# A change to a kernel

A Trainium2 kernel in raw Bass. Each change is traced through the code before it is run; then its result is given, and at the end why.

## The inputs

From the reference program:

~~~python
D_MODEL = 1024
BATCH = 1
SEQ = 512
DEPTH = 1
N_MIXERS = 2
D_FF = 4 * D_MODEL
EPS = 1e-6
GLA_HEADS = 4
GLA_DK = D_MODEL // 2
GLA_DV = D_MODEL
GLA_HEAD_K = GLA_DK // GLA_HEADS
GLA_HEAD_V = GLA_DV // GLA_HEADS
GLA_GATE_RANK = 16
GLA_GATE_NORM = 16.0
GLA_CHUNK = 64
GLA_IN = 2 * GLA_DK + 2 * GLA_DV + GLA_GATE_RANK
FOX_HEADS = 16
FOX_HEAD_DIM = D_MODEL // FOX_HEADS
FOX_BLOCK = 128
FOX_IN = 3 * D_MODEL + FOX_HEADS + D_MODEL
GDN_HEAD_K = 128
GDN_HEAD_V = 128
GDN_HEADS = D_MODEL // GDN_HEAD_V
GDN_CONV = 4
GDN_CHUNK = 64
GDN_QK_DIM = GDN_HEADS * GDN_HEAD_K
GDN_V_DIM = GDN_HEADS * GDN_HEAD_V
GDN_CONV_DIM = 2 * GDN_QK_DIM + GDN_V_DIM
ATT_HEAD_DIM = 128
ATT_HEADS = D_MODEL // ATT_HEAD_DIM
ATT_KV_HEADS = 2
ATT_Q_DIM = ATT_HEADS * ATT_HEAD_DIM
ATT_KV_DIM = ATT_KV_HEADS * ATT_HEAD_DIM
IDX_HEADS = 8
IDX_DIM = 64
TOPK_MAX = 256
Q_BLOCK = 128
ROPE_THETA = 500000.0
ROPE_FRACTION = 4
D_FF_2 = 4 * D_MODEL
_drawn_inputs = setup_inputs
def setup_inputs(seed=0):
    out = dict(first_inputs(seed))
    for name, value in second_inputs(seed + 1).items():
        if name != "x":
            out[name + "_2"] = value
    return out
def setup_inputs(seed=0):
    import zlib
    import numpy as np
    out = dict(_drawn_inputs(seed))
    spreads = {}
    factors = {'norm_mix_g_2': 3.689,
     'gdn_norm_g_2': 7.784,
     'q_norm_g_2': 8.0,
     'k_norm_g_2': 8.0,
     'norm_mlp_g_2': 11.252}
    for name, (base, spread) in spreads.items():
        noise = np.random.default_rng([zlib.crc32(name.encode()), seed]).standard_normal(out[name].shape)
        drawn = base * np.exp(spread * noise) if base else spread * noise
        out[name] = __import__('jax').numpy.asarray(drawn.astype(out[name].dtype))
    for name, factor in factors.items():
        out[name] = (out[name] * factor).astype(out[name].dtype)
    return out
~~~

## The kernel

This version passes the check below. Parts that the changes do not touch are left out, as marked.

~~~python
from contextlib import ExitStack
import numpy as np
import concourse.bass as bass
from concourse import mybir
F32 = mybir.dt.float32
F32R = mybir.dt.float32r
U32 = mybir.dt.uint32
ALU = mybir.AluOpType
ACT = mybir.ActivationFunctionType
AX = mybir.AxisListType
P = 128
SEQ, D, DFF = 512, 1024, 4096
# ... lines 13 to 18 left out
GLA_H, GLA_K, GLA_V = 4, 128, 256
GLA_RANK = 16
GLA_GATE_NORM = 16.0
# ... lines 22 to 38 left out
NOT_CAUSAL = -3.0e38
# ... lines 40 to 75 left out
def build(nc, t, out, const_square, const_wide, gb_rows):
    with ExitStack() as ctx:
# ... lines 78 to 83 left out
        def sems(names, reuse=False):
            got = []
            for name in names.split():
                s[name] = cleared.pop() if reuse and cleared else sem(name)
                got.append(s[name])
            return got
# ... lines 90 to 119 left out
        arena = sb("arena", [P, 22528])
        at = [0]
        def take(*shape):
            n = int(np.prod(shape))
            v = arena[:, at[0]:at[0] + n]
            at[0] += n
            assert at[0] <= 22400, at[0]
            if len(shape) == 2:
                v = v.rearrange("p (a b) -> p a b", a=shape[0])
            if len(shape) == 3:
                v = v.rearrange("p (a b c) -> p a b c", a=shape[0], b=shape[1])
            return v
# ... lines 132 to 145 left out
        sems("piece_in w_hi_ready w_ready phase_done x_in x_in1 x_in2 x_in3 params_in consts_in out_done")
# ... lines 147 to 150 left out
        class Panel:
            def __init__(self, base, per, h, u):
                self.par = (base + u) % 2
                self.n = base + u + per * h
                self.k = (base + u - self.par) // 2 + (per // 2) * h
                self.key = (base, per, h, u)
            def next(self):
                base, per, h, u = self.key
                return Panel(base, per, h, u + 1)
# ... lines 160 to 173 left out
        def dve_split(dve, q):
            dve.wait_ge(s["w_hi_ready"], q.n + 1)
            dve.tensor_tensor(w_lo[q.par][:], raw[q.par][:], w_hi[q.par][:].bitcast(F32),
                              ALU.subtract).then_inc(s["w_ready"], 1)
# ... lines 178 to 195 left out
        N_GLA = 1
        N_WO0 = N_GLA + 6 * GLA_H
# ... lines 198 to 217 left out
        sems("memsets h_ready")
        start_sems = sems("mix_in x_t x_s x_a par_t par_s n_sq n_t n_ln n_r n_bc n_ss n_r0 n_hi")
        N_Q0 = Panel(N_GLA, 12, 0, 0)
# ... lines 221 to 314 left out
        def act_start(act):
# ... lines 316 to 323 left out
            def high(k):
                act.wait_ge(s["x_t"], k + 1)
                act.activation(h_hi[:, k], b[k % 6][:], ACT.Copy, scale=gains[:, k:k + 1]).then_inc(s["n_hi"], 1)
# ... lines 327 to 351 left out
            act.wait_ge(s["memsets"], 2)
            act.activation(r_col, sq_sum, ACT.Ln, scale=1.0 / D, bias=eps[:]).then_inc(s["n_ln"], 1)
            act.wait_ge(s["n_ln"], 1)
            act.activation(r_col, r_col, ACT.Exp, scale=-0.5).then_inc(s["n_r"], 1)
            act.wait_ge(s["par_t"], 2)
            act.copy(gains[:, KT:N_GAIN], b[2][:, KT:N_GAIN]).then_inc(s["par_s"], 1)
            act.wait_ge(s["par_t"], 3)
            act.copy(conv_w[:], b[3][:, 0:CONV * 24]).then_inc(s["par_s"], 1)
            act_split(act, Panel(N_GLA, 12, 0, 2))
            for k in range(5, KT):
                keep_x(k)
            act.wait_ge(s["n_ss"], 1)
            act.copy(r_0, b[4][:]).then_inc(s["n_r0"], 1)
        def dve_start(dve):
            dve.sem_inc(s["w_ready"], 2)
            dve.sem_inc(bank_free[0], 1)
            dve.sem_inc(bank_free[1], 1)
            dve.memset(ones[:], 1.0).then_inc(s["memsets"], 1)
            dve.memset(eps[:], EPS).then_inc(s["memsets"], 1)
            q = Panel(N_GK, 0, 0, 0)
            dve.wait_ge(s["w_hi_ready"], 1)
            dve.tensor_tensor(w_lo[q.par][:, :, 0:GLA_RANK], raw[q.par][:, :, 0:GLA_RANK],
                              w_hi[q.par][:, :, 0:GLA_RANK].bitcast(F32), ALU.subtract).then_inc(s["w_ready"], 1)
            def low(k):
                dve.wait_ge(s["n_hi"], k + 1)
                dve.scalar_tensor_tensor(h_lo[:, k], b[k % 6][:], gains[:, k:k + 1], h_hi[:, k].bitcast(F32),
                                         ALU.mult, ALU.subtract).then_inc(s["h_ready"], 1)
            def keep_x(k):
                dve.tensor_copy(x[:, k], b[k][:]).then_inc(s["x_s"], 1)
            low(0)
            low(1)
            keep_x(0)
            keep_x(1)
            low(2)
            low(3)
            keep_x(2)
            keep_x(3)
            low(4)
            low(5)
            dve_split(dve, N_Q0)
            low(6)
            low(7)
            dve_split(dve, N_Q0.next())
            dve.wait_ge(mm_done[q.par], 2)
            dve.tensor_copy(gk_low[0:GLA_RANK, :], g_bank[q.par][0:GLA_RANK, :]).then_inc(s["gkl"], 1)
            dve.wait_ge(s["gkl"], 1)
            dve.sem_inc(bank_free[q.par], 1)
            dve.wait_ge(s["n_sq"], 2 * TT)
            dve.tensor_tensor(sq_sum, sq_cols[:, 0], sq_cols[:, 1], ALU.add).then_inc(s["n_t"], 1)
            dve.wait_ge(s["n_r"], 1)
            dve.tensor_copy(tiles(r_wide), r_col.unsqueeze(2).broadcast_to([P, TT, P])).then_inc(s["n_bc"], 1)
            dve.wait_ge(s["par_s"], 3)
            dve.tensor_scalar(gains[:, G_ON:G_ON + 3], gains[:, G_ON:G_ON + 3], 0.5, None, ALU.mult).then_inc(s["memsets"], 1)
            dve_split(dve, Panel(N_GLA, 12, 0, 2))
        def pe_norm(pe):
            pe.wait_ge(s["n_bc"], 1)
            pe.wait_ge(s["x_a"], 1)
            for tt in range(TT):
                last = pe.matmul(b[4][:, tt * P:(tt + 1) * P], r_wide[:, tt * P:(tt + 1) * P], ident[:], start=True, stop=True)
            last.then_inc(s["n_ss"], 1)
        at[0] = keep_at = 6 * SEQ
        keep = take(SEQ)
        gk_up = take(512)
        gk_low = take(SEQ)
        b_all = take(GLA_H, SEQ)
        head_in = take(6, SEQ)
        own, at[0] = at[0], 0
        head_in = [head_in, take(6, SEQ)]
        assert at[0] <= keep_at
        at[0] = own
        v_tok = take(TT, GLA_V)
        arg = take(2, SEQ)
        ex = take(2, SEQ)
        mlev = take(2, SEQ)
        sm = take(2, SEQ)
        a_t, a_p = take(TT, P), take(TT, CHUNK)
        gt, gm = [mlev[:, 0], mlev[:, 1], sm[:, 0], sm[:, 1]], [arg[:, 0], arg[:, 1], ex[:, 0], ex[:, 1]]
        eb, qe, kd = take(SEQ), take(SEQ), take(SEQ)
        kd_tok = take(TT, P)
        state = take(TT, GLA_V)
# ... lines 432 to 440 stand in the diff
            return b[2 + c // 2][:, (c % 2) * GLA_V:(c % 2 + 1) * GLA_V]
        def sp_gla(sp):
            sp.dma_start(gk_up[0:GLA_RANK, :], t["l0_w_gk_up"]).then_inc(s["gk_in"], 16)
            sp.dma_start(keep, const_wide[4]).then_inc(s["gk_in"], 16)
            w = rows(t["l0_w_in"])
            def head(h, first):
                starts = [GLA_Q0 + P * h, GLA_K0 + P * h, GLA_V0 + 2 * P * h, GLA_V0 + P + 2 * P * h,
                          GLA_R0 + 2 * P * h, GLA_R0 + P + 2 * P * h]
                for u, c in enumerate(starts):
                    if u >= first:
                        load(sp, Panel(N_GLA, 6, h, u), [(w[:, :, bass.ds(c, P)], 0)])
                    if first and u == 1:
                        sp_consts(sp)
            head(0, 1)
            with sp.Fori(1, GLA_H) as h:
                head(h, 0)
        def pe_gates(pe):
            q = N_Q0.next()
            pe_eighth(pe, q, 0)
            pe_eighth(pe, q, 1)
            pe_norm(pe)
            for k in range(2, 6):
                pe_eighth(pe, q, k)
            pe.wait_ge(s["gk_in"], 32)
            pe.wait_ge(s["gkl"], 2)
            pe.wait_ge(s["par_s"], 3)
            pe.wait_ge(s["x_a"], 4)
            for h in range(GLA_H):
                pe.matmul(b[h][:], gk_up[0:GLA_RANK, h * P:(h + 1) * P], gk_low[0:GLA_RANK, :],
                          start=True, stop=True).then_inc(s["gk_ps"], 1)
            pe_eighth(pe, q, 6)
            pe_eighth(pe, q, 7)
        def act_gates(act):
            def sizes(h):
                act.wait_ge(s["gk_ps"], h + 1)
                act.activation(gt[h], b[h][:], ACT.Abs, bias=gains[:, G_BGK + h:G_BGK + h + 1]).then_inc(s["ga"], 1)
            def logs(h):
                act.wait_ge(s["ga"], h + 1)
                act.activation(gt[h], gt[h], ACT.Exp, scale=-1.0).then_inc(s["ge"], 1)
                act.wait_ge(s["ge"], h + 1)
                act.activation(gt[h], gt[h], ACT.Ln, bias=1.0).then_inc(s["gl"], 1)
            act.wait_ge(s["par_s"], 2)
            sizes(0)
            sizes(1)
            logs(0)
            act_split(act, Panel(N_GLA, 12, 0, 3))
            logs(1)
            sizes(2)
            sizes(3)
            logs(2)
            logs(3)
            act_split(act, Panel(N_GLA, 12, 0, 4))
        def dve_gates(dve, evac, exponent):
            def least(h):
                dve.wait_ge(s["ga"], h + 1)
                dve.tensor_scalar(gm[h], b[h][:], gains[:, G_BGK + h:G_BGK + h + 1], 0.0,
                                  ALU.add, ALU.min).then_inc(s["gm"], 1)
            def sums(h):
                dve.wait_ge(s["gm"], h + 1)
                dve.wait_ge(s["gl"], h + 1)
# ... lines 501 to 508 stand in the diff
            dve.wait_ge(s["gk_in"], 32)
            least(0)
            least(1)
# ... lines 512 to 527 stand in the diff
        NL = GL + 1
        def halves(ap, n=TT):
            return ap.rearrange("p (t i) -> p t i", t=n)
        def gla_heads(eng, body):
            with eng.Fori(0, GLA_H // 2 - 1) as hp2:
                body(hp2, 0, True)
                body(hp2, 1, True)
            body(GLA_H // 2 - 1, 0, True)
            body(GLA_H // 2 - 1, 1, False)
        def pe_part(pe, q, i):
            pe_eighth(pe, q, 2 * i)
            pe_eighth(pe, q, 2 * i + 1)
        def pe_blocks(pe, bk, left, right):
            for tt in range(TT):
                for c in range(2):
                    last = pe.matmul(bk[part_of(c), tt * CHUNK:(tt + 1) * CHUNK], left[:, chunk(tt, c)],
                                     right[:, chunk(tt, c)], start=True, stop=True, skip_group_check=True)
            return last
        def pe_gla(pe):
            for u in (2, 3):
                pe_panel(pe, Panel(N_GLA, 12, 0, u), h_hi, h_lo)
            def body(hp2, e, front):
                h = 2 * hp2 + e
                qf, kf, vf = head_in[e][:, 0], head_in[e][:, 1], head_in[e][:, 2:4]
                def part(*js):
                    done = 2 * (GLA_H - 1)
                    for j in js:
                        if front or j < 8:
                            pe_part(pe, Panel(N_GLA, 12, hp2, 6 * e + 4 + j // 4), j % 4)
                        elif j < 8 + 2 * done:
                            if j == 8:
                                pe.wait_ge(s["gla_done"], GLA_H)
                            pe_eighth(pe, Panel(N_WO0, 0, 0, (j - 8) // done), (j - 8) % done, m_hi, m_lo)
                pe.wait_ge(s["q_in"], h + 1)
                pe.wait_ge(s["k_in"], h + 1)
                last = pe_blocks(pe, b[0], kf, qf)
                last.then_inc(s["slev"], 1)
                part(0, 1, 2)
                pe.wait_ge(s["oln"], h + 1)
                for xh in range(2):
                    pe.wait_ge(s["v_in"], 2 * h + xh + 1)
                    for tt in range(TT):
                        last = pe.transpose(b[4 + xh][:, tt * P:(tt + 1) * P], vf[:, xh, tt * P:(tt + 1) * P], ident[:])
                    last.then_inc(s["vt_ps"], 1)
                for lv in range(GL):
                    pe.wait_ge(s["mlev_r"], GL * h + lv + 1)
                    if lv >= 1:
                        pe.wait_ge(s["at_r"] if lv == 1 else s["sm_r"], NL * h + 1 if lv == 1 else GL * h + lv - 1)
                    m = mlev[:, lv % 2]
                    if lv < LEVELS:
                        last = pe_blocks(pe, b[(lv + 1) % 2], m, m)
                    else:
                        for tt in range(TT):
                            last = pe.matmul(b[(lv + 1) % 2][part_of(0), tt * CHUNK:(tt + 1) * CHUNK], m[:, chunk(tt, 0)],
                                             m[:, chunk(tt, 1)], start=True, stop=True, skip_group_check=True)
                    last.then_inc(s["slev"], 1)
                    part(*range(2 * lv + 3, 2 * lv + 5 - (lv == LEVELS - 1)) if lv < LEVELS else (14,))
                pe.wait_ge(s["kd_r"], h + 1)
                pe.wait_ge(s["y1"], 2 * h + 2)
                for tt in range(TT):
                    c = slice(tt * P, (tt + 1) * P)
                    last = pe.transpose(b[2][:, c], kd[:, c], ident[:])
                last.then_inc(s["kdt_ps"], 1)
                part(15)
                pe.wait_ge(s["kdt_sb"], h + 1)
                pe.wait_ge(s["vt_sb"], 2 * h + 2)
                for c in range(TT - 1):
                    last = pe.matmul(u_at(c), kd_tok[:, c, :], v_tok[:, c, :], start=True, stop=True)
                last.then_inc(s["u_ps"], 1)
                part(16, 17, 18, 19)
                pe.wait_ge(s["at_r"], NL * (h + 1))
                pe.wait_ge(s["sm_r"], GL * (h + 1))
                pe.wait_ge(s["st_r"], (TT - 1) * (h + 1))
                pe.wait_ge(s["qe_r"], h + 1)
                for xh in range(2):
                    vc = slice(xh * P, (xh + 1) * P)
                    for tt in range(TT):
                        pe.matmul(b[2 + xh][:, tt * P:(tt + 1) * P], v_tok[:, tt, vc], a_t[:, tt, :],
                                  start=True, stop=False, skip_group_check=True)
                        if tt:
                            cc = slice(P * tt, P * (tt + 1))
                            last = pe.matmul(b[2 + xh][:, cc], state[:, tt, vc], qe[:, cc],
                                             start=False, stop=True, skip_group_check=True)
                    last.then_inc(s["o_ps"], 1)
                part(20, 21)
                pe.wait_ge(s["osum"], h + 1)
                pe.matmul(b[4][:], ones[:], osq[:, 0], start=True, stop=True).then_inc(s["on_ps"], 1)
                part(22, 23)
            gla_heads(pe, body)
        def act_gla(act):
            def gate(g, e, u):
                act.wait_ge(s["z_in"], 2 * g + u - 3)
                act.activation(tgate[:, u - 4], head_in[e][:, u], ACT.Tanh, scale=0.5).then_inc(s["tg"], 1)
            def decay(g, i):
                act.wait_ge(s["arg_r"], NL * g + i + 1)
                act.activation(arg[:, i % 2], arg[:, i % 2], ACT.Abs).then_inc(s["ab_r"], 1)
                act.wait_ge(s["ab_r"], NL * g + i + 1)
                if i == 2:
# ... lines 626 to 636 stand in the diff
            act.sem_inc(s["oln"], 1)
            def body(hp2, e, front):
                h = 2 * hp2 + e
                yb = head_in[e][:, 2:4]
                def q(u):
                    return Panel(N_GLA, 12, hp2, 6 * e + u)
                act_split(act, q(5))
                decay(h, 2)
                decay(h, 3)
                for xh in range(2):
                    act.wait_ge(s["vt_ps"], 2 * h + xh + 1)
                    act.copy(v_tok[:, :, xh * P:(xh + 1) * P], tiles(b[4 + xh][:])).then_inc(s["vt_sb"], 1)
                act_split(act, q(6))
                gate(h, e, 4)
                decay(h, 4)
                decay(h, 5)
                act_split(act, q(7))
                gate(h, e, 5)
                decay(h, 6)
                decay(h, 7)
                if front:
                    act_split(act, q(8))
                act.wait_ge(s["kdt_ps"], h + 1)
                act.copy(kd_tok, tiles(b[2][:])).then_inc(s["kdt_sb"], 1)
                if front:
                    act_split(act, q(9))
                    act_split(act, q(10))
                for xh in range(2):
                    act.wait_ge(s["o_ps"], 2 * h + xh + 1)
                    act.activation(osq[:, xh], b[2 + xh][:], ACT.Square).then_inc(s["osq_r"], 1)
                log_tables(act)
                act.wait_ge(s["on_ps"], h + 1)
                act.activation(rb, b[4][:], ACT.Ln, scale=1.0 / GLA_V, bias=eps[:]).then_inc(s["oln"], 1)
                act.wait_ge(s["oln"], h + 2)
                act.activation(rb, rb, ACT.Exp, scale=-0.5).then_inc(s["or_r"], 1)
                if front:
                    tanh_tables(act)
                    decay(h + 1, 0)
                    decay(h + 1, 1)
                    to_start(h + 1)
                for xh in range(2):
                    act.wait_ge(s["y2"], 2 * h + xh + 1)
                    act.copy(m_hi[:, bass.ds(2 * h + xh, 1)].rearrange("p a t -> p (a t)"), yb[:, xh]).then_inc(s["y_hi"], 1)
            gla_heads(act, body)
        def dve_gla(dve):
            def evac(g, e, u, q):
                dst = head_in[e % 2][:, u]
                wait_panel(dve, q)
                if u == 0:
                    dve.scalar_tensor_tensor(dst, g_bank[q.par][:], GLA_K ** -0.5, r_0, ALU.mult, ALU.mult).then_inc(s["q_in"], 1)
                    dve.wait_ge(s["q_in"], g + 1)
                elif u == 1:
                    dve.tensor_tensor(dst, g_bank[q.par][:], r_0, ALU.mult).then_inc(s["k_in"], 1)
                    dve.wait_ge(s["k_in"], g + 1)
                elif u < 4:
                    dve.tensor_tensor(dst, g_bank[q.par][:], r_0, ALU.mult).then_inc(s["v_in"], 1)
                    dve.wait_ge(s["v_in"], 2 * g + u - 1)
                else:
                    dve.tensor_tensor(dst, g_bank[q.par][:], r_0, ALU.mult).then_inc(s["z_in"], 1)
                    dve.wait_ge(s["z_in"], 2 * g + u - 3)
                dve.sem_inc(bank_free[q.par], 1)
            def gated(g, e, u):
                dst = head_in[e][:, u]
                dve.wait_ge(s["tg"], 2 * g + u - 3)
                dve.scalar_tensor_tensor(dst, tgate[:, u - 4], 1.0, dst, ALU.add, ALU.mult).then_inc(s["zg"], 1)
            def exponent(g, i):
                bh = b_all[:, bass.ds(g, 1)].rearrange("p a t -> p (a t)")
                w, c = (P, P - 1) if i == 0 else (1 << i, (1 << i) // 2 - 1)
                v = bh.rearrange("p (c t) -> p c t", t=w)
                if i >= 2:
                    dve.wait_ge(s["ex_r"], NL * g + i - 1)
                dve.tensor_tensor(arg[:, i % 2].rearrange("p (c t) -> p c t", t=w), v,
                                  v[:, :, c:c + 1].broadcast_to([P, SEQ // w, w]), ALU.subtract).then_inc(s["arg_r"], 1)
            dve_gates(dve, evac, exponent)
            def body(hp2, e, front):
                h = 2 * hp2 + e
                gate, yb = head_in[e][:, 4:6], head_in[e][:, 2:4]
                def q(u):
                    return Panel(N_GLA, 12, hp2, 6 * e + u)
                exponent(h, 2)
                dve.wait_ge(s["slev"], NL * h + 1)
                dve.tensor_tensor(a_p, halves(b[0][:, 0:TT * CHUNK]), half_mask(0), ALU.mult).then_inc(s["at_r"], 1)
                dve_split(dve, q(5))
                for lv in range(GL):
                    if lv + 3 <= GL:
                        exponent(h, lv + 3)
# ... lines 723 to 738 left out
                    if lv % 2 == 0 and (front or lv < 4):
                        dve_split(dve, q(6 + lv // 2))
                    if lv == 1 or lv == 3:
                        evac(h, e, 4 + lv // 2, q(4 + lv // 2))
                    if lv == 2 or lv == 4:
                        gated(h, e, 3 + lv // 2)
                    if lv == 5 and front:
                        evac(h + 1, e + 1, 0, q(6))
                if front:
                    evac(h + 1, e + 1, 1, q(7))
                    dve_split(dve, q(9))
                for c in range(TT - 1):
                    dve.wait_ge(s["u_ps"], h + 1)
                    u = u_at(c)
                    if c == 0:
                        dve.wait_ge(s["eb_r"], h + 1)
                        dve.tensor_copy(state[:, 1], u).then_inc(s["st_r"], 1)
                    else:
                        dve.wait_ge(s["st_r"], (TT - 1) * h + c)
                        e1 = P * (c + 1) - 1
                        dve.scalar_tensor_tensor(state[:, c + 1], state[:, c], eb[:, e1:e1 + 1], u,
                                                 ALU.mult, ALU.add).then_inc(s["st_r"], 1)
                if front:
                    evac(h + 1, e + 1, 2, q(8))
                    dve_split(dve, q(10))
# ... lines 764 to 769 left out
                if front:
                    exponent(h + 1, 0)
                    exponent(h + 1, 1)
# ... lines 773 to 776 left out
                if front:
                    evac(h + 1, e + 1, 3, q(9))
                for xh in range(2):
                    dve.wait_ge(s["y_hi"], 2 * h + xh + 1)
                    i = bass.ds(2 * h + xh, 1)
# ... lines 782 to 787 left out
        def pool_gla(pool):
            with pool.Fori(0, GLA_H // 2) as hp2:
                for e in range(2):
# ... lines 791 to 798 left out
                    pool.wait_ge(s["ex_r"], NL * h + 1)
                    pool.tensor_tensor(kd, kf, ex[:, 0], ALU.mult).then_inc(s["kd_r"], 1)
                    for lv in range(GL):
                        w = 1 << lv
                        pool.wait_ge(s["ex_r"], NL * h + lv + 2)
# ... lines 804 to 807 left out
                        ev = ex[:, (lv + 1) % 2]
# ... lines 809 to 812 left out
                    pool.wait_ge(s["eb_r"], h + 1)
                    pool.tensor_tensor(qe, qf, eb, ALU.mult).then_inc(s["qe_r"], 1)
        sems("w_hi xt_ps xt_sb tok_sq tok_r")
# ... lines 816 to 819 left out
        def sp_panels(sp, base, w):
            with sp.Fori(0, KT // 2) as m:
                for u in range(2):
                    load(sp, Panel(base, 2, m, u), [(w[:, :, bass.ds(2 * P * m + P * u, P)], 0)])
# ... lines 824 to 842 left out
        def act_wout(act, base, i, gain):
            for k in range(KT):
# ... lines 845 to 848 left out
                act.activation(lay_in[i][0][:, k], x[:, k], ACT.Copy, scale=gains[:, gain + k:gain + k + 1]).then_inc(s["w_hi"], 1)
# ... lines 850 to 866 left out
        def dve_wout(dve, base, i, gain):
            for k in range(KT):
# ... lines 869 to 871 left out
                if k < KT - 1:
                    dve_split(dve, q.next().next())
# ... lines 874 to 876 left out
                if i == 0 and 2 <= k <= 5:
                    for done in (gla_sems + gate_sems + start_sems)[k - 2::4]:
                        dve.sem_clear(done)
        sems("w2_in0 w2_in1 w2_hi w2_lo w2_t hid_sq hid_s hid_hi hid_lo tile_done half_done sum_r "
# ... lines 881 to 1036 left out
        def dve_mlp(dve, base, i):
# ... lines 1038 to 1059 left out
            for g in range(GROUPS):
                n = GROUPS * i + g
                for j in range(KT):
                    q, u, e = up_panel(base, g, j), j // 2, j % 2
                    z = QT * n + u
                    if g == 0 and j == 0:
                        dve_split(dve, q.next())
# ... lines 1067 to 1075 left out
                    if not (i == 1 and g == GROUPS - 1 and j >= KT - 2):
                        dve_split(dve, q.next().next())
# ... lines 1078 to 1159 left out
        def act_back_high(act, k):
# ... lines 1161 to 1163 left out
            act.activation(h_hi[:, f], b[BACK[k]][:], ACT.Copy, scale=both[:, f:f + 1]).then_inc(s["f_hi"], 1)
# ... lines 1165 to 1201 left out
        def act_two_norms(act):
            act.wait_ge(s["f_t"], 1)
            act.activation(rf_col, two_sum[:, 0], ACT.Ln, scale=1.0 / D, bias=eps[:]).then_inc(s["f_ln"], 1)
            act.wait_ge(s["f_ln"], 1)
            act.activation(rf_col, rf_col, ACT.Exp, scale=-0.5).then_inc(s["f_r"], 1)
            act.wait_ge(s["f_t"], 3)
            act.activation(r1_col, two_sum[:, 1], ACT.Ln, scale=1.0 / D, bias=eps[:]).then_inc(s["f_ln"], 1)
            act.wait_ge(s["f_ln"], 2)
            act.activation(r1_col, r1_col, ACT.Exp, scale=-0.5).then_inc(s["f_r"], 1)
# ... lines 1211 to 1298 left out
        sems("t_in in1 z_ga z_ge z_gl z_gt z_mx z_sp z_g z_gb z_ea z_b wk_ps wk_sb gbt_ps gbt_sb "
# ... lines 1300 to 1457 left out
        def act_in1(act):
            dst = [small] + [iqs[:, j] for j in range(4)] + [ak[:, 0], ak[:, 1], av[:, 0], av[:, 1]]
            for u in range(1, 9):
# ... lines 1461 to 1474 left out
                if u == 5:
# ... lines 1476 to 1479 left out
                    act.activation(hp[0:GDN_H, 2:3], hp[0:GDN_H, 1:2], ACT.Exp).then_inc(s["z_ea"], 1)
                    act.wait_ge(s["z_ga"], 1)
                    act.activation(g, g, ACT.Exp, scale=-1.0).then_inc(s["z_ge"], 1)
# ... lines 1483 to 1486 left out
                    act.activation(gb[32:32 + GDN_H, :], small[32:32 + GDN_H, :], ACT.Tanh, scale=0.5).then_inc(s["z_gt"], 1)
# ... lines 1488 to 1499 left out
            for i in range(2):
                act.wait_ge(s["r_ss"], i + 1)
                act.activation(key_r[i], b[4 + i][:], ACT.Ln, scale=1.0 / P, bias=eps[:]).then_inc(s["r_ln"], 1)
            for i in range(2):
                act.wait_ge(s["r_ln"], i + 1)
                act.activation(key_r[i], key_r[i], ACT.Exp, scale=-0.5).then_inc(s["r_r"], 1)
            tanh_tables(act)
            for h in range(ATT_H):
# ... lines 1508 to 1515 left out
                act.activation(o_att[:, h], g_bank[q.par][:], ACT.Tanh, scale=0.5).then_inc(s["gtb_in"], 1)
# ... lines 1517 to 1519 left out
            for i in range(ATT_H + 1):
# ... lines 1521 to 1530 left out
                if i >= 1:
                    r = q_sq[:, ATT_ORDER[i - 1]]
                    act.wait_ge(s["r_ss"], i + 2)
                    act.activation(r, b[3 + i % 2][:], ACT.Ln, scale=1.0 / P, bias=eps[:]).then_inc(s["r_ln"], 1)
                    act.wait_ge(s["r_ln"], i + 2)
                    act.activation(r, r, ACT.Exp, scale=-0.5).then_inc(s["r_r"], 1)
        def act_exponentials(act, i, e):
            act.wait_ge(s["nms"], i + 1)
            for q in S_ORDER:
                m = ms[e][:, off[q]:off[q] + P * (q + 1)]
                act.activation(m, m, ACT.Exp, scale=P ** -0.5, bias=n_max[:, 4 * e + q:4 * e + q + 1],
                               accum_out=r_sum[:, 4 * e + q:4 * e + q + 1]).then_inc(s["ex_a"], 1)
        def dve_in1(dve):
            dve.memset(gb[0:64, :], 0.0).then_inc(s["z_b"], 1)
            def split(u):
                dve_split(dve, Panel(N_IN1, 0, 0, u))
# ... lines 1547 to 1737 left out
        def dve_att(dve):
# ... lines 1739 to 1747 left out
            def scores(i, e):
                for n, q in enumerate(S_ORDER):
# ... lines 1750 to 1752 left out
                    dve.tensor_tensor_reduce(out=ms[e][:, off[q]:off[q] + w], in0=bk[:, o:o + w], in1=sel[:, off[q]:off[q] + w],
                                             scale=1.0, scalar=NOT_CAUSAL, op0=ALU.add, op1=ALU.max,
# ... lines 1755 to 1776 left out
            for i in range(ATT_H):
# ... lines 1778 to 1782 left out
                if i == ATT_H - 2:
                    dve.wait_ge(s["w_ready"], N_GDN + 3)
                    dve_split(dve, gdn_first[1])
# ... lines 1786 to 1834 left out
        cleared += gla_sems + gate_sems + start_sems
        sems("c_chain ub0 c_in c_y c_s tz_t tz_d gb_out bc_in eg_r l_sq l_ss l_ln l_r l_y kb_r vb_r "
# ... lines 1837 to 2010 left out
        def act_gdn(act):
# ... lines 2012 to 2018 left out
            def tanh(p, u):
# ... lines 2020 to 2030 left out
                act.activation(tz[u % 2], src, ACT.Tanh, scale=0.5).then_inc(s["tz_t"], 1)
# ... lines 2032 to 2037 left out
            def l2_logs(p):
                log_tables(act)
                for u in range(4):
                    act.wait_ge(s["l_ss"], 4 * p + u + 1)
                    act.activation(l2_r[u], b[u][:], ACT.Ln, scale=0.25, bias=eps[:]).then_inc(s["l_ln"], 1)
                tanh_tables(act)
            def l2_root(p, u):
                act.wait_ge(s["l_ln"], 4 * p + u + 1)
                act.activation(l2_r[u], l2_r[u], ACT.Exp, scale=-0.5).then_inc(s["l_r"], 1)
            def decays(p):
                for e in range(2):
                    act.wait_ge(s["dm_b"], 2 * p + e + 1)
                    act.activation(dec[e], dec[e], ACT.Exp).then_inc(s["dm_c"], 1)
                    act.activation(eg_b[:, e], gc_b[:, e], ACT.Exp).then_inc(s["eg_r"], 1)
            def to_end(p):
                for e in range(2):
                    act.wait_ge(s["ek_a"], 2 * p + e + 1)
                    act.activation(ek[:, e], ek[:, e], ACT.Exp, scale=-1.0).then_inc(s["ek_b"], 1)
# ... lines 2056 to 2059 left out
            def out_roots(p):
                for e in range(2):
                    act.wait_ge(s["oo_ss"], 2 * p + e + 1)
                    act.activation(r_o[:, e], b[2 * e][:], ACT.Ln, scale=1.0 / P, bias=eps[:]).then_inc(s["oo_ln"], 1)
                for e in range(2):
                    act.wait_ge(s["oo_ln"], 2 * p + e + 1)
                    act.activation(r_o[:, e], r_o[:, e], ACT.Exp, scale=-0.5).then_inc(s["oo_r"], 1)
# ... lines 2067 to 2125 left out
        def dve_gdn(dve):
# ... lines 2127 to 2220 left out
            def panels(p):
# ... lines 2222 to 2226 left out
                for u in range(6):
                    if u:
                        silu(p, u - 1)
                    dve_split(dve, gdn_panel(p, u + 2))
# ... lines 2231 to 2237 left out
                dve_split(dve, gdn_panel(p, 8))
# ... lines 2239 to 2242 left out
                dve_split(dve, gdn_panel(p, 9))
# ... lines 2244 to 2252 left out
                dve_split(dve, gdn_panel(p, 10))
            eye = half_mask(0, TT)
            def small(p):
# ... lines 2256 to 2262 left out
                for lv in range(1, LEVELS - 1):
# ... lines 2264 to 2269 left out
                    if lv == 2:
                        dve_split(dve, gdn_panel(p, 11))
# ... lines 2272 to 2435 left out
~~~

## The check

Each version is built for the chip and then run in the instruction-level simulator with its race detector on. The run must end, and the outputs must be finite and agree with the reference within bounds. A version can fail by a data race, a semaphore race, a deadlock, NaN or inf, wrong values, a read of memory that it has not written, or a refusal by the build. The simulator fills memory that was never written with NaN and refuses most reads of bytes that still belong to an earlier tile.

## Change 1, to the kernel above

~~~diff
--- before.py
+++ after.py
@@ -432,9 +432,10 @@
         osq = ex
         rb = take(SEQ)
         r_wide, tgate = rb, take(2, SEQ)
+        gm[2:] = [take(SEQ), take(SEQ)]
         assert at[0] <= 22400 - 2 * P
         sems("gk_in")
-        gate_sems = sems("gkl gk_ps ga ge gl gm gd gscan gbs")
+        gate_sems = sems("gkl gk_ps ga ge gl gm gd gscan")
         gla_sems = sems("z_in zg q_in k_in v_in vt_ps vt_sb tg arg_r ab_r ex_r mlev_r slev at_r eb_r qe_r kd_r kdt_ps kdt_sb "
              "u_ps sm_r st_r o_ps osq_r osum on_ps oln or_r y1 y2 y_hi gla_done")
         def u_at(c):
@@ -501,8 +502,6 @@
                 dve.tensor_tensor(gm[h], gm[h], gt[h], ALU.subtract).then_inc(s["gd"], 1)
                 dve.wait_ge(s["gd"], h + 1)
                 dve.tensor_tensor_scan(b_all[:, h], keep, gm[h], 0.0, ALU.mult, ALU.add).then_inc(s["gscan"], 1)
-                dve.wait_ge(s["gscan"], h + 1)
-                dve.tensor_scalar(b_all[:, h], b_all[:, h], 1.0 / GLA_GATE_NORM, None, ALU.mult).then_inc(s["gbs"], 1)
             dve.wait_ge(s["n_r0"], 1)
             dve.tensor_tensor(gk_low[0:GLA_RANK, :], gk_low[0:GLA_RANK, :], r_0[0:GLA_RANK, :], ALU.mult).then_inc(s["gkl"], 1)
             evac(0, 0, 0, N_Q0)
@@ -512,16 +511,16 @@
             sums(0)
             evac(0, 0, 1, Panel(N_GLA, 12, 0, 1))
             dve_split(dve, Panel(N_GLA, 12, 0, 3))
+            sums(1)
+            dve.wait_ge(s["gscan"], 2)
+            exponent(0, 0)
+            exponent(0, 1)
+            evac(0, 0, 2, Panel(N_GLA, 12, 0, 2))
+            dve_split(dve, Panel(N_GLA, 12, 0, 4))
             least(2)
             least(3)
-            sums(1)
-            evac(0, 0, 2, Panel(N_GLA, 12, 0, 2))
             sums(2)
             sums(3)
-            dve.wait_ge(s["gbs"], 1)
-            exponent(0, 0)
-            exponent(0, 1)
-            dve_split(dve, Panel(N_GLA, 12, 0, 4))
             evac(0, 0, 3, Panel(N_GLA, 12, 0, 3))
             dve.sem_inc(s["gla_done"], 1)
         GL = LEVELS + 1
@@ -626,11 +625,12 @@
                     act.wait_ge(s["kd_r"], g + 1)
                 if i >= 3:
                     act.wait_ge(s["mlev_r"], GL * g + i - 2)
-                act.activation(ex[:, i % 2], arg[:, i % 2], ACT.Exp, scale=-1.0).then_inc(s["ex_r"], 1)
+                act.activation(ex[:, i % 2], arg[:, i % 2], ACT.Exp, scale=-1.0 / GLA_GATE_NORM).then_inc(s["ex_r"], 1)
             def to_start(g):
-                act.activation(eb, b_all[:, bass.ds(g, 1)].rearrange("p a t -> p (a t)"), ACT.Exp).then_inc(s["eb_r"], 1)
+                act.activation(eb, b_all[:, bass.ds(g, 1)].rearrange("p a t -> p (a t)"), ACT.Exp, scale=1.0 / GLA_GATE_NORM
+                               ).then_inc(s["eb_r"], 1)
             tanh_tables(act)
-            act.wait_ge(s["gbs"], 1)
+            act.wait_ge(s["gscan"], 1)
             to_start(0)
             decay(0, 0)
             decay(0, 1)
~~~

### Trace

1. The hunks in order.
 - Hunk 1: `gm[2:] = [take(SEQ), take(SEQ)]` moves the third and fourth gate buffers out of `ex` into fresh arena columns, and semaphore `gbs` leaves `gate_sems`.
 - Hunk 2: `sums` loses its `gscan` wait and the multiply of `b_all[:, h]` by 1/16.
 - Hunk 3: DVE order becomes `sums(1)`, wait `gscan` 2, `exponent(0, 0)`, `exponent(0, 1)`, `evac` u=2, split of panel 4, `least(2)`, `least(3)`, `sums(2)`, `sums(3)`, `evac` u=3.
 - Hunk 4: ACT applies 1/16 as an activation scale in `decay` and `to_start`, and waits `gscan` 1 where it waited `gbs` 1.

2. Space, in fp32 columns, with TT = 4. `at` starts at 3072. `keep` takes it to 3584, `gk_up` 4096, `gk_low` 4608, `b_all` 6656, the first `head_in` 9728. The second `head_in` sits at 0..3072 and `at` is restored to 9728. Then `v_tok` 10752, `arg` 11776, `ex` 12800, `mlev` 13824, `sm` 14848, `a_t` 15360, `a_p` 15616, `eb`/`qe`/`kd` 17152, `kd_tok` 17664, `state` 18688, `rb` 19200, `tgate` 20224. The two new tiles end at 21248. The assert allows 22400 - 256 = 22144, so it holds with 896 columns (3584 bytes) left.

3. Could the new columns 20224..21248 hold start-phase data still being read? The placement of start buffers is in left-out lines. The first write is `least(2)`, far behind `dve.wait_ge(s["n_r0"], 1)`. That value follows from `n_sq` at 2*TT, `n_r`, `n_bc` and `n_ss`, so the squares and norm inputs are finished. No printed access reaches these columns in between.

4. Who writes `gm[2]` and `gm[3]` before reading? `least(h)` writes the whole tile with `tensor_scalar(gm[h], b[h][:], ...)` and increments `gm`; `sums(h)` waits `gm` h+1 before the in-place subtract, and waits `gd` h+1 before the scan. Both names resolve through the same list, mutated while building, before the functions run. The operands are SBUF, plus one PSUM input in `least`, so nothing new in legality arises.

5. Does `exponent(0, 0)` overwrite `arg[:, 0]`, which is `gm[0]`, too early? The scan of `gm[0]` raises `gscan` to 1 and the scan of `gm[1]`, which is `arg[:, 1]`, raises it to 2. The added `dve.wait_ge(s["gscan"], 2)` stands before both exponents. It covers the read of `b_all[:, 0]` as well. The Trainium skill's VectorE page warns that a same-engine read after write needs a semaphore; this wait is that semaphore.

6. What else went with the removed block? The `gscan` wait guarded only the in-place multiply. Columns `b_all[:, 1]` to `b_all[:, 3]` are read by `exponent(1, ...)` and onward. Between scan 3 and any such read lies `evac(0, 0, 3)`, a later DVE instruction that increments `v_in` and is waited for, followed by further waited DVE work. VectorE is strict FIFO in the skill's PSUM page, so that later increment covers scan 3 as well. ACT reads `b_all[:, h + 1]` in `to_start(h + 1)` after the `arg_r` waits of `decay(h + 1, 0)` and `decay(h + 1, 1)`, whose increments come from DVE instructions behind all of this.

7. Can ACT and Pool now run ahead into live gate buffers while `sums(2)` and `sums(3)` are unfinished? `arg_r` reaches 2 before `least(2)`, so ACT may do `decay(0, 0)` and `decay(0, 1)`, writing `arg` and `ex`. `ex` is no longer `gm[2]`/`gm[3]`, and `arg` holds dead `gm[0]`/`gm[1]`. ACT itself reaches there only after `act_gates`, so `gt[2]`, `gt[3]` are already written.
 Pool then sees `ex_r` 2 and may write `mlev[:, 0]`, which is `gt[0]`. Its last reader is the subtract of `sums(0)`, completed under `gd` 1 before the scan, hence before `gscan` 2. `mlev[:, 1]` = `gt[1]` needs `gd` 2, which is likewise done.
 Pool's next level wants `ex_r` 3, from `exponent(0, 2)` in the DVE body, after `sums(3)`. The live `gt[2]`, `gt[3]` are `sm`; `sm_r` is raised in unprinted lines, but its inputs are `slev` products, which step 8 places later.

8. PSUM: `least(2)` and `least(3)` read `b[2]`, `b[3]` later than before. Could PE reach those banks first? In `pe_gla` the body writes `b[0]` after `q_in` 1 and `k_in` 1; `k_in` comes after `least(0)`. It then writes `b[4]` and `b[5]`, with `v_in` 2 needed for the second, and that is raised only by `evac(0, 0, 3)` behind `sums(3)`. `b[1]`, then `b[2]`, come after that wait in PE order. Between ACT and DVE, `least(h)` waits `ga` h+1 before reading `b[h]`; ACT does not read it again in `act_gates`. No bank meeting remains.

9. Deadlock: DVE now waits for the split of panel 4 before `least(2)`. `dve_split` waits `w_hi_ready`, raised by `act_split` at the end of `act_gates`. The `sizes` and `logs` ahead of it wait on `gk_ps`, `ga`, `ge`, none of which needs `least(2)`. `act_split`'s own waits are left out; reuse of parity buffers points to panel 2 on PE, whose split ran in `dve_start` and whose bank was freed by `evac(0, 0, 0)`. Panel 3 needs split 3 and the bank of panel 1, both ahead. `sums(1)` needs `gl` 2, behind `act_split` of panel 3, the same dependence that existed ahead of `evac` u=2. No cycle appears. `evac` u=2 still precedes split 4, so `w_lo` of that parity is past panel 2.

10. Semaphores: `gscan` counts 1 to 4 from DVE alone, with thresholds 1 and 2 met by a single producer. The clearing slice `(gla_sems + gate_sems + start_sems)[k - 2::4]` shifts `start_sems` by one place, and all of those are long finished. `cleared` has one member fewer while `gate_sems` allocated one fewer, so the total does not grow.

11. Values: exp(-|B_t - B_c|/16) equals the old exp of scaled differences, and `eb` = exp(B/16). The subtraction is linear, so scaling after it is equal up to rounding. The printed readers of `b_all` are `exponent` and `to_start`, and both paths receive 1/16 exactly once. `decay` for every i and g goes through the one edited line.

12. Weighing: the riskiest new access is `exponent(0, 0)` and `exponent(0, 1)` writing `arg` while later gates are still in progress. It is closed by `dve.wait_ge(s["gscan"], 2)` together with the relocation of `gm[2:]`. Residual doubt lies only in left-out lines. The forecast is a pass.

Verdict before the run: it passes the check (chance of passing: 90 in 100).

### Result

The version passed the check. It also gave the right result on a Trainium2 chip.

## Why change 1 passed

A near version failed with a data race:

~~~text
RaceCondition: Single-core race (core 0)
WRITE(arena) without proper synchronization with prior op READ(arena) which is DVE instruction #32, but this WRITE is only synchronized with DVE instructions through #31.
Prior Instruction I-12407 : DVE TensorScalarPtr wait:S[gd]>=2 out=[dt.float32@arena_set+5120:[[22528, 128], [1, 512]]] in=[dt.float32@arena_set+3072:[[22528, 128], [1, 512]], 0, dt.float32@arena_set+11264:[[22528, 128], [1, 512]]] op0=AluOpType.mult reverse0=False op1=AluOpType.add reverse1=False apply_transpose=False is_tensor_scalar_addr=False is_scalar_tensor_tensor=True is_tensor_tensor_scan=True negate_second_output=False  update:S[gscan]++1
[cut]
~~~

From that version to this one:

~~~diff
--- before.py
+++ after.py
@@ -513,5 +513,5 @@
             dve_split(dve, Panel(N_GLA, 12, 0, 3))
             sums(1)
-            dve.wait_ge(s["gscan"], 1)
+            dve.wait_ge(s["gscan"], 2)
             exponent(0, 0)
             exponent(0, 1)
~~~

The easiest place to break was the move of `exponent(0, 0)` and `exponent(0, 1)` to just behind `sums(1)`. They write `arg[:, 0]` and `arg[:, 1]`, which are `gm[0]` and `gm[1]`, the inputs of the first two scans. Hunk 2 also deleted the per-head wait on `gscan`. The line that keeps it right is `dve.wait_ge(s["gscan"], 2)`: scan 1, which reads `arg[:, 1]`, must be complete before `exponent(0, 1)` writes there; the write of `arg[:, 0]` by `exponent(0, 0)` needs only scan 0.

The near version waited for 1. Its message names the prior read as I-12407: input offset 11264, output 5120, wait `S[gd]>=2`. Recounted, 11264 is `arg[:, 1]` and 5120 is `b_all[:, 1]`, so this is the scan in `sums(1)`. The write was synchronized only through the DVE instruction before that scan. The message as shown does not name the writer; likely it is `exponent(0, 1)`. The rule, from the message: a write on VectorE needs a wait or an explicit drain that covers the engine's earlier read of the same bytes.

ACT and Pool may then start early on `arg`, `ex` and `mlev[:, 0]`. `gm[2:] = [take(SEQ), take(SEQ)]` keeps the later gates out of `ex`. The 1/16 survives once in each of the printed uses, `decay` and `to_start`.

The trace in hindsight. The forecast was right. Step 5 decided it: scan 1 reads `arg[:, 1]`, and the wait at 2 precedes the exponents; the near version's message confirms exactly that pair's read side. In the old order `evac` u=2 and its `v_in` wait stood between scan 1 and the write of `arg[:, 1]` by `exponent(0, 1)`, which `gbs` at 1 did not cover; the exponents now come ahead of that `evac`, and the added wait at 2 takes over that duty. The column sums recount to 21248 against 22144, and the message's offsets 3072, 5120 and 11264 agree with them. Step 3 rested on left-out placement of the start buffers, step 7 on unprinted lines for `sm_r`, and step 9 on left-out waits of `act_split`. The pass settles these doubts for the simulator; the separate chip run gave the right result.

To carry over. When a later step is hoisted on VectorE and per-item waits are deleted, match each buffer it overwrites to its last reader, and check that the remaining wait's threshold counts that reader and not only the producer of the data it reads.
